# A change to a kernel

A Trainium2 kernel in Tile. Each change is traced through the code before it is run; then its result is given, and at the end why.

## The inputs

From the reference program:

~~~python
D_MODEL = 1024
BATCH = 1
SEQ = 1024
DEPTH = 1
SSM_HEADS = 16
SSM_HEAD_DIM = 64
SSM_WIDTH = SSM_HEADS * SSM_HEAD_DIM
SSM_GROUPS = 2
SSM_STATE = 128
CONV_WIDTH = 4
CHUNK = 128
CONV_DIM = SSM_WIDTH + 2 * SSM_GROUPS * SSM_STATE
ATT_HEADS = 16
ATT_HEAD_DIM = 64
ATT_WIDTH = ATT_HEADS * ATT_HEAD_DIM
Q_BLOCK = 128
MIX_WIDTH = SSM_WIDTH + ATT_WIDTH
D_FF = 4 * D_MODEL
SPLITS = [SSM_WIDTH,
          SSM_WIDTH + CONV_DIM,
          SSM_WIDTH + CONV_DIM + SSM_HEADS,
          SSM_WIDTH + CONV_DIM + SSM_HEADS + ATT_WIDTH,
          SSM_WIDTH + CONV_DIM + SSM_HEADS + 2 * ATT_WIDTH,
          SSM_WIDTH + CONV_DIM + SSM_HEADS + 3 * ATT_WIDTH]
IN_COLS = SPLITS[-1] + ATT_HEADS
DEEPNORM_ALPHA = (2.0 * DEPTH) ** 0.25
DEEPNORM_BETA = (8.0 * DEPTH) ** -0.25
LN_EPS = 1e-5
RMS_EPS = 1e-5
kernel_name = "hymba_ssd_fox_deepnorm_adaln"
_drawn_inputs = setup_inputs
def setup_inputs(seed: int = 0) -> dict:
    key = jax.random.key(seed)
    ks = jax.random.split(key, 24)
    f32 = jnp.float32
    nrm = lambda k, shape, s: jax.random.normal(k, shape, f32) * s
    dt0 = jnp.exp(jax.random.uniform(ks[6], (DEPTH, SSM_HEADS), f32,
                                     np.log(1e-3).astype(np.float32), np.log(1e-1).astype(np.float32)))
    return {
        "x": nrm(ks[0], (BATCH, SEQ, D_MODEL), 1.0),
        "c": nrm(ks[1], (BATCH, D_MODEL), 1.0),
        "w_ada": nrm(ks[2], (DEPTH, D_MODEL, 6 * D_MODEL), 0.5 * D_MODEL ** -0.5),
        "b_ada": nrm(ks[3], (DEPTH, 6 * D_MODEL), 0.01),
        "w_in": nrm(ks[4], (DEPTH, D_MODEL, IN_COLS), D_MODEL ** -0.5),
        "conv_w": nrm(ks[5], (DEPTH, CONV_WIDTH, CONV_DIM), CONV_WIDTH ** -0.5),
        "conv_b": nrm(ks[7], (DEPTH, CONV_DIM), 0.01),
        "dt_bias": dt0 + jnp.log(-jnp.expm1(-dt0)),
        "a_log": jnp.log(jax.random.uniform(ks[8], (DEPTH, SSM_HEADS), f32, 1.0, 16.0)),
        "d_skip": 1.0 + nrm(ks[9], (DEPTH, SSM_HEADS), 0.1),
        "ssm_norm_w": 1.0 + nrm(ks[10], (DEPTH, SSM_WIDTH), 0.05),
        "f_bias": jax.random.uniform(ks[11], (DEPTH, ATT_HEADS), f32, 1.0, 4.0),
        "attn_norm_w": 1.0 + nrm(ks[12], (DEPTH, ATT_WIDTH), 0.05),
        "w_out": nrm(ks[13], (DEPTH, MIX_WIDTH, D_MODEL), DEEPNORM_BETA * MIX_WIDTH ** -0.5),
        "ln1_g": 1.0 + nrm(ks[14], (DEPTH, D_MODEL), 0.05),
        "ln1_b": nrm(ks[15], (DEPTH, D_MODEL), 0.01),
        "w_ff_in": nrm(ks[16], (DEPTH, D_MODEL, D_FF), D_MODEL ** -0.5),
        "w_ff_out": nrm(ks[17], (DEPTH, D_FF, D_MODEL), DEEPNORM_BETA * D_FF ** -0.5),
        "ln2_g": 1.0 + nrm(ks[18], (DEPTH, D_MODEL), 0.05),
        "ln2_b": nrm(ks[19], (DEPTH, D_MODEL), 0.01),
    }
def setup_inputs(seed=0):
    import zlib
    import numpy as np
    out = dict(_drawn_inputs(seed))
    spreads = {}
    factors = {'b_ada': 3.593,
     'conv_b': 8.0,
     'ssm_norm_w': 3.402,
     'attn_norm_w': 3.369,
     'ln1_b': 5.587,
     'ln2_b': 5.694}
    for name, (base, spread) in spreads.items():
        noise = np.random.default_rng([zlib.crc32(name.encode()), seed]).standard_normal(out[name].shape)
        drawn = base * np.exp(spread * noise) if base else spread * noise
        out[name] = __import__('jax').numpy.asarray(drawn.astype(out[name].dtype))
    for name, factor in factors.items():
        out[name] = (out[name] * factor).astype(out[name].dtype)
    return out
~~~

## The kernel

This version passes the check below. Parts that the changes do not touch are left out, as marked.

~~~python
from contextlib import ExitStack, contextmanager
import concourse.bass as bass
import concourse.tile as tile
from concourse import mybir
from concourse.masks import make_identity
from concourse._compat import with_exitstack
F32 = mybir.dt.float32
F32R = mybir.dt.float32r
BF16 = mybir.dt.bfloat16
AF = mybir.ActivationFunctionType
ALU = mybir.AluOpType
PSUM = bass.MemoryType.PSUM
DRAM = bass.MemoryType.DRAM
P = 128
D = 1024
T = 1024
KT = D // P
TB = T // P
NH = 16
NPAIR = 8
NF = 32
ALPHA = 2.0 ** 0.25
LN_EPS = 1e-5
RMS_EPS = 1e-5
NEG = -1.0e30
TAPS = None
@with_exitstack
def layer_kernel(ctx, tc, x, xT, cols, rows3, w_ada, b_ada, w_in, w_dtf, w_out, ln_rows, w1, w2, out):
    nc = tc.nc
    def tap(name, t):
        if TAPS is not None and name in TAPS:
            shape = list(t.shape)
            o = nc.dram_tensor(f"tap_{name}", shape, F32, kind="ExternalOutput").ap()
            nc.sync.dma_start(out=o, in_=t)
    cst = ctx.enter_context(tc.tile_pool(name="cst", bufs=1))
    sb = ctx.enter_context(tc.tile_pool(name="sb", bufs=1))
    sm = ctx.enter_context(tc.tile_pool(name="sm", bufs=4))
    ps = ctx.enter_context(tc.tile_pool(name="ps", bufs=1, space=PSUM))
    dr = ctx.enter_context(tc.tile_pool(name="dr", bufs=1, space=DRAM))
    SLOTS = {"hx": 8, "qk": 8, "v": 4, "w": 3, "raw": 2, "P": 5, "pt": 4, "cum": 2, "misc": 3, "ex": 3}
    def T4(tag, name, dt=F32, shape=(P, 1024)):
        return sb.tile(list(shape), dt, name=name, tag=tag, bufs=SLOTS[tag])
    def R4(tag, name, shape=(P, 1024)):
        return T4(tag, name, F32R, shape)
    PB = {"mm": 1, "S": 2, "t": 2, "o": 1}
    def PT(tag, name, shape=(P, 512), dt=F32):
        return ps.tile(list(shape), dt, name=name, tag=tag, bufs=PB[tag])
    def mm(o, l, r, start, stop):
        nc.tensor.matmul(o, l, r, start=start, stop=stop)
    def load(o, i):
        return nc.sync.dma_start(out=o, in_=i)
    store = load
    @contextmanager
    def after(ins):
        with tc.issue_after(ins.ins):
            yield
    def split(raw, hi, lo, hi_eng="pool", scale=None, lo_eng="dve"):
        if scale is None:
            if hi_eng == "pool":
                nc.gpsimd.tensor_scalar(hi, raw, 1.0, 1.0, op0=ALU.mult, op1=ALU.mult)
            elif hi_eng == "act":
                nc.scalar.copy(hi, raw)
            else:
                nc.vector.tensor_copy(hi, raw)
            eng = nc.vector if lo_eng == "dve" else nc.gpsimd
            eng.tensor_tensor(lo, raw, hi.bitcast(F32), op=ALU.subtract)
        else:
            nc.scalar.activation(hi, raw, AF.Copy, scale=scale)
            nc.vector.scalar_tensor_tensor(lo, raw, scale, hi.bitcast(F32), op0=ALU.mult, op1=ALU.subtract)
    identf = cst.tile([P, P], F32, name="identf")
    make_identity(nc, identf)
    identb = cst.tile([P, P], BF16, name="identb")
    nc.vector.tensor_copy(identb, identf)
    ones = cst.tile([P, P], F32, name="ones")
    nc.vector.memset(ones, 1.0)
    tri = cst.tile([P, P], F32, name="tri")
    nc.gpsimd.affine_select(tri, ones, pattern=[[1, P]], compare_op=ALU.is_ge, fill=0.0, base=0,
                            channel_multiplier=-1)
    maskf = cst.tile([P, P], F32, name="maskf")
# ... lines 80 to 82 left out
    maskb = cst.tile([P, P], BF16, name="maskb")
    nc.vector.tensor_copy(maskb, maskf)
    mhalf = cst.tile([P, 8], F32, name="mhalf")
    nc.vector.memset(mhalf, -0.5)
    sgn = cst.tile([P, 32], F32, name="sgn")
    nc.vector.memset(sgn[:, :16], 1.0)
    nc.vector.memset(sgn[:, 16:], -1.0)
    col = cst.tile([P, 156], F32, name="col")
# ... lines 91 to 97 left out
    c_act = cst.tile([P, KT], F32, name="c_act")
    nc.scalar.activation(c_act, col[:, 0:8], AF.Silu)
    SH1, SC1, G1, SH2, SC2, G2 = range(6)
    mod_t = cst.tile([P, 6, KT], F32, name="mod_t")
    def ada_sum(sec, j, tag, name):
        raw = T4(tag, "raw_ada", shape=(P, KT, P))
        load(raw, w_ada[sec * 8 + j])
        nc.gpsimd.tensor_tensor(raw, raw, c_act.unsqueeze(2).broadcast_to([P, KT, P]), op=ALU.mult)
        red = sb.tile([P, P], F32, name="ada_red", tag="q2", bufs=4)
        nc.vector.tensor_reduce(red, raw.rearrange("p k c -> p c k"), axis=mybir.AxisListType.X, op=ALU.add)
        return red
    hT = []
    marks = {}
    ADA_TAGS = ["P"] * 5 + ["pt"] * 4 + ["cum"] * 2 + ["P"] * 5
    HI_DVE = 5
    PE_ADA = 2
    def h_tile(j):
# ... lines 115 to 129 left out
        t = sb.tile([P, 2, T], F32R, name="h_hl", tag="hx", bufs=SLOTS["hx"])
# ... lines 131 to 134 left out
    def ada_rest(sec, j):
# ... lines 136 to 138 left out
        if sec in (G1, G2):
            mm(pst, ones, red, True, True)
            if j == 0:
                gsum[sec] = dr.tile([P, 1024], F32, name=f"grow{sec}")
            g = sb.tile([P, P], F32, name="ada_g", tag="q2", bufs=4)
# ... lines 144 to 150 left out
    def ada_some(n):
        for g in pend:
            next(g, None)
        pend.clear()
        for _ in range(min(n, len(rest))):
            g = ada_rest(*rest.pop(0))
            next(g)
            pend.append(g)
    def w_prep(src, hi_eng="pool", tag="w"):
        raw = T4("raw", "raw_w", shape=(P, KT, P))
        ld = load(raw, src)
        w = []
        for kh in range(2):
            t = R4(tag, "w_hl", (P, 2, 4, P))
            split(raw[:, kh * 4:kh * 4 + 4, :], t[:, 0], t[:, 1], hi_eng)
            w.append(t)
        return w, ld
    def wk_(w, k):
        return w[k // 4][:, 0, k % 4, :], w[k // 4][:, 1, k % 4, :]
    def proj(w, half, M=P, o=None, tag="mm", ks=range(KT)):
        if o is None:
            o = PT(tag, "mm_ps")
        ts = slice(half * 512, half * 512 + 512)
        for k in ks:
            whi, wlo = wk_(w, k)
            mm(o[:M], whi, hT[k][0][:, ts], k == 0, False)
            mm(o[:M], whi, hT[k][1][:, ts], False, False)
            mm(o[:M], wlo, hT[k][0][:, ts], False, k == KT - 1)
        return o
    h_tile(0)
    dtf_w = T4("misc", "dtf_w", shape=(P, KT, 32))
    load(dtf_w, w_dtf)
    dtf_t = R4("misc", "dtf_hl", (P, 2, KT, 32))
    split(dtf_w, dtf_t[:, 0], dtf_t[:, 1], "dve")
    ZI, XI, QI, KI, VI = 0, 8, 20, 28, 36
    w_first = [w_prep(w_in[XI + 8], "dve")[0]]
    for j in range(1, KT):
        h_tile(j)
    row3 = cst.tile([P, 48], F32, name="row3")
    load(row3, rows3.partition_broadcast(P))
    dtfb = row3[:, 0:32]
    alog = row3[:, 32:48]
    dtf_raw = T4("misc", "dtf_raw")
    for half in range(2):
        o = proj([dtf_t[:, :, 0:4, :], dtf_t[:, :, 4:8, :]], half, 32, tag=("mm", "o")[half])
        nc.vector.tensor_copy(dtf_raw[:32, half * 512:half * 512 + 512], o[:32])
    tp = PT("t", "t_ps", (P, 8, 32))
    for b in range(TB):
        nc.tensor.transpose(tp[:, b, :], dtf_raw[:32, b * P:(b + 1) * P], identf[:32, :32])
    dtn = cst.tile([P, 8, 32], F32, name="dtn")
    nc.vector.tensor_tensor(dtn, tp, dtfb.unsqueeze(1).broadcast_to([P, 8, 32]), op=ALU.add)
    nc.vector.tensor_tensor(dtn, dtn, sgn.unsqueeze(1).broadcast_to([P, 8, 32]), op=ALU.mult)
    wk = T4("misc", "wk", shape=(P, 4, 256))
    u, s_, s2, q_ = (wk[:, i, :] for i in range(4))
    av = dtn.rearrange("p a b -> p (a b)")
# ... lines 206 to 216 left out
    nc.vector.scalar_tensor_tensor(av, q_, 2.0, u, op0=ALU.mult, op1=ALU.add)
    an = cst.tile([P, 16], F32, name="an")
    nc.scalar.activation(an, alog, AF.Exp)
    al = cst.tile([P, 8, 32], F32, name="al")
    nc.vector.tensor_scalar(an, an, -1.0, None, op0=ALU.mult)
    nc.vector.tensor_tensor(al[:, :, :16], dtn[:, :, :16], an.unsqueeze(1).broadcast_to([P, 8, 16]), op=ALU.mult)
    nc.vector.tensor_copy(al[:, :, 16:], dtn[:, :, 16:])
    cst_ps = PT("t", "cs_ps", (P, 2, 8, 32))
    csp, ttp = cst_ps[:, 0], cst_ps[:, 1]
    for o, w in ((csp, tri), (ttp, ones)):
        mm(o.rearrange("p a b -> p (a b)"), w, al.rearrange("p a b -> p (a b)"), True, True)
    cs = cst.tile([P, 8, 32], F32, name="cs")
    tot = cst.tile([P, 8, 32], F32, name="tot")
    nc.vector.tensor_copy(tot, ttp)
    nc.vector.tensor_copy(cs, csp)
    dte = cst.tile([P, 8, 16], F32, name="dte")
    nc.vector.tensor_tensor(dte, tot[:, :, :16], cs[:, :, :16], op=ALU.subtract)
    nc.scalar.activation(dte, dte, AF.Exp)
    etot = cst.tile([P, 8, 16], F32, name="etot")
    nc.scalar.activation(etot, tot[:, :, :16], AF.Exp)
    rowd = dr.tile([32, T], F32, name="rowd")
    def row_form(first):
        rows = T4("misc", "rows")
        for hb in range(2):
            rp = PT("t", "r_ps")
            for b in range(4):
                nc.tensor.transpose(rp[:16, b * P:(b + 1) * P], cs[:, hb * 4 + b, first:first + 16], identf)
            nc.vector.tensor_copy(rows[:16, hb * 512:hb * 512 + 512], rp[:16])
        load(rowd[first:first + 16, :], rows[:16])
    row_form(0)
    def forget_rows():
        off = cst.tile([P, 8, 16], F32, name="off")
        nc.vector.tensor_copy(off[:, 0, :], tot[:, 0, 16:])
        for b in range(1, 7):
            nc.vector.tensor_tensor(off[:, b, :], off[:, b - 1, :], tot[:, b, 16:], op=ALU.add)
        nc.vector.tensor_tensor(cs[:, 1:, 16:], cs[:, 1:, 16:], off[:, 0:7, :], op=ALU.add)
        row_form(16)
# ... lines 254 to 273 left out
    def z_tile(i):
        w, _ = w_prep(w_in[ZI + i])
        z = T4("qk", "z_s")
        for half in range(2):
            o = proj(w, half, tag="t")
            nc.scalar.activation(z[:, half * 512:half * 512 + 512], o, AF.Silu)
        return z
    persist = ["P", "P", "P", "P", "P", "pt"]
    CT, BN, CBM = [], [], []
    def group_prep(g):
        wb = w_first[0] if g == 0 else None
        bT = conv_tile(8 + g, "qk", "qk", wb, PT("S", "b_ps", (P, 1024)) if g == 0 else None)
        cT = conv_tile(10 + g, "qk", persist[3 * g], None, PT("S", "c_ps", (P, 1024)) if g == 0 else None)
# ... lines 287 to 295 left out
        nc.vector.tensor_tensor(cbm, cbp, tri.unsqueeze(1).broadcast_to([P, 8, P]), op=ALU.mult)
# ... lines 297 to 299 left out
    yd = dr.tile([16, P, T], F32, name="yd")
# ... lines 301 to 346 left out
    FR_AT = 0
# ... lines 348 to 350 left out
    xz = [(conv_tile(0, "qk", "qk", w_x), z_tile(0))]
    for p in range(NPAIR - 1):
        wn = w_prep(w_in[XI + p + 1])[0]
        ssd(p, *xz[p])
        xz.append((conv_tile(p + 1, "qk", "qk", wn), z_tile(p + 1)))
# ... lines 356 to 360 left out
    def qkv(p, st):
        ws = [w_prep(w_in[QI + p])]
        yield
        for n, idx, scale in (("q", KI + p, 0.125), ("k", VI + p, 1.0), ("v", None, None)):
# ... lines 365 to 372 left out
            for half in range(2):
# ... lines 374 to 378 left out
                if idx is not None:
                    e = sm.tile([P, 512], F32, name="qk_e", tag="o_half", bufs=2)
# ... lines 381 to 400 left out
    def probs(st, h, g, cum):
# ... lines 402 to 404 left out
        for i in range(2):
            tb = 2 * g + i
            W = (tb + 1) * P
# ... lines 408 to 423 left out
            m = sm.tile([P, 4], F32, name="m", tag="m", bufs=6)
# ... lines 425 to 432 left out
    def swap(st, h, g):
        q1 = st["q"][h]
        t0 = 2 * g * P
        q2 = sb.tile([P, 256], F32R, name="q2", tag="q2", bufs=4)
        store(q2[0:64, :].bitcast(F32), q1[64:128, t0:t0 + 256].bitcast(F32))
        store(q2[64:128, :].bitcast(F32), q1[0:64, t0:t0 + 256].bitcast(F32))
        st.setdefault("q2", {})[h, g] = q2
# ... lines 440 to 459 left out
    def finish(p, g, o, yT):
        gs = slice(g * 256, g * 256 + 256)
        for h in range(2):
            mine = slice(h * 64, h * 64 + 64)
            other = slice(64 - h * 64, 128 - h * 64)
            ot = sm.tile([P, 256], F32, name="o_half", tag="o_2", bufs=2)
# ... lines 466 to 473 left out
    def mod_row(sec, tag, name):
        g = T4(tag, name)
        bb = T4("v", "b_row")
        load(g, gsum[sec])
        load(bb, b_ada[sec * 1024:(sec + 1) * 1024].unsqueeze(0).broadcast_to([P, 1024]))
        nc.vector.scalar_tensor_tensor(g, g, 1.0, bb, op0=ALU.add, op1=ALU.add)
        return g
    def row(i, tag, name):
        r = T4(tag, name) if tag != "hx" else sb.tile([P, 1024], F32, name=name, tag="hx", bufs=SLOTS["hx"])
        load(r, ln_rows[i:i + 1, :].broadcast_to([P, 1024]))
        return r
    def wout_prep(k, tag):
        raw = T4("raw", "raw_o")
        load(raw, w_out[k * P:(k + 1) * P, :])
        if tag == "hx":
            t = sb.tile([P, 2, 1024], F32R, name="wo_hl", tag="hx", bufs=SLOTS["hx"])
# ... lines 490 to 499 left out
    def y_block(part, tb, rtag):
        raw = T4(rtag, "y_raw", shape=(P, KT, P))
# ... lines 502 to 509 left out
        red = sb.tile([P, P], F32, name="sq_red", tag="q2", bufs=4)
        nc.vector.tensor_reduce(red, raw.rearrange("p k t -> p t k"), axis=mybir.AxisListType.X, op=ALU.add)
        return [parts, red]
    def y_rms(y):
        o = PT("S" if "last" in marks else "t", "rms_ps", (P, 2))
        mm(o[:, 0:1], y[1], ones[:, 0:1], True, True)
        r = sm.tile([P, 2], F32, name="r_rms", tag="r_rms", bufs=4)
        nc.vector.tensor_scalar(r[:, 0:1], o[:, 0:1], 1.0 / 1024.0, RMS_EPS, op0=ALU.mult, op1=ALU.add)
        nc.gpsimd.tensor_tensor(r[:, 1:2], r[:, 0:1], mhalf[:, 0:1], op=ALU.pow)
        y[1] = r[:, 1:2]
    def out_mm(o, y, wo, half, ks):
        ds = slice(half * 512, half * 512 + 512)
        for k in ks:
            yhi, ylo = y[0][k // 4][:, 0, k % 4, :], y[0][k // 4][:, 1, k % 4, :]
            mm(o, yhi, wo[k][0][:, ds], k == 0, False)
            mm(o, yhi, wo[k][1][:, ds], False, False)
            mm(o, ylo, wo[k][0][:, ds], False, k == KT - 1)
    u0d = dr.tile([TB, P, D], F32, name="u0d")
# ... lines 528 to 533 left out
        for tb in range(TB):
# ... lines 535 to 562 left out
    PIECES = {p: (0, 3, 1, 3) for p in range(NPAIR)}
    PIECES[6] = (2, 2, 3, 1)
    PIECES[7] = (0, 1, 2, 3)
    WO_STEP = 3
    Y1_AT = 5
    SSD_AT = 3
    QK_DONE = 13
    Q_DONE = 9
    part1 = {}
    sts = [dict() for _ in range(NPAIR)]
    for i, _ in enumerate(qkv(0, sts[0])):
# ... lines 574 to 579 left out
    def start(unit):
        p, g, h = unit
        if g == 0 and h == 0:
            for hh in range(2):
                cum = T4("cum", "cumrow")
                marks["cum"] = load(cum, rowd[16 + 2 * p + hh:17 + 2 * p + hh, :].broadcast_to([P, T]))
                cums[hh] = cum
            ys[p] = T4("misc", "y_attT")
        return probs(sts[p], h, g, cums[h])
    done = {}
    def fills():
        for p in range(1, NPAIR):
            done[p] = 0
            for _ in qkv(p, sts[p]):
                done[p] += 1
                yield
            done[p] = 99
        yield from out_ssm(part1)
    fill = fills()
    def fill_to(p, count):
        while done.get(p, 0) < count:
            next(fill)
# ... lines 602 to 604 left out
    ops = None
# ... lines 606 to 614 left out
        for _ in range(PIECES[p][g]):
# ... lines 616 to 626 left out
    g2t = cst.tile([P, 8], F32, name="g2t")
    b2t = cst.tile([P, 8], F32, name="b2t")
# ... lines 629 to 631 left out
    def norm(u, o=None, act=False):
        st = sm.tile([P, 2, 6], F32, name="bn", tag="bn", bufs=2)
        mv = sm.tile([P, 4], F32, name="mv", tag="mv", bufs=2)
        for i in range(2):
            ds = slice(i * 512, i * 512 + 512)
            if o is not None:
                nc.vector.tensor_tensor(u[:, ds], u[:, ds], o[i], op=ALU.add)
            nc.vector.bn_stats(st[:, i, :], u[:, ds])
        nc.vector.bn_aggr(mv[:, 0:2], st)
        nc.vector.tensor_scalar(mv[:, 2:3], mv[:, 1:2], LN_EPS, None, op0=ALU.add)
        nc.gpsimd.tensor_tensor(mv[:, 3:4], mv[:, 2:3], mhalf[:, 0:1], op=ALU.pow)
        if act is None:
            return mv
        if act:
            nc.vector.scalar_tensor_tensor(mv[:, 2:3], mv[:, 0:1], -1.0, mv[:, 3:4], op0=ALU.mult, op1=ALU.mult)
            nc.scalar.activation(u, u, AF.Identity, bias=mv[:, 2:3], scale=mv[:, 3:4])
        else:
            nc.vector.tensor_scalar(u, u, mv[:, 0:1], mv[:, 3:4], op0=ALU.subtract, op1=ALU.mult)
    for _ in fill:
        pass
    wo = part1["wo"]
    g1row = mod_row(G1, "v", "g1row")
    x2d = dr.tile([TB, P, D], F32, name="x2d")
    def add(eng, o, a, b):
        eng.tensor_tensor(o, a, b, op=ALU.add)
    def sub(eng, o, a, b):
        eng.tensor_tensor(o, a, b, op=ALU.subtract)
    def HX(name, dt=F32, shape=(P, 4, 512)):
        return sb.tile(list(shape), dt, name=name, tag="hx", bufs=SLOTS["hx"])
    hb_hl = {o: [HX("h2_hl", F32R, (P, 2, 2, 512)) for _ in range(2)] for o in (1, 2, 3)}
    hf = [HX("h2_f") for _ in range(2)]
    t2f = [T4("ex", "h2_t2", shape=(P, 2, 512)) for _ in range(2)]
    t3f = [T4(tag, "h2_t3", shape=(P, 2, 512)) for tag in ("ex", "P")]
    def to_h2(tb, u):
        js = slice(tb % 4 * P, (tb % 4 + 1) * P)
        eng = nc.vector if tb == TB - 1 else nc.gpsimd
        hts = []
        for hb in range(2):
            tp = PT("S", "t_ps")
            for b in range(4):
                k = hb * 4 + b
                nc.tensor.transpose(tp[:, b * P:(b + 1) * P], u[:, k * P:(k + 1) * P], identf)
            if tb < 4:
                ht = hf[hb][:, :, js]
            else:
                ht = sm.tile([P, 4, P], F32, name="h2_t", tag="o_half", bufs=2)
            for b in range(4):
                k = hb * 4 + b
                nc.scalar.activation(ht[:, b, :], tp[:, b * P:(b + 1) * P], AF.Identity, bias=b2t[:, k:k + 1],
                                     scale=g2t[:, k:k + 1])
            hts.append(ht)
            o = (1, 2)[hb] if tb < 4 else (None, 3)[hb]
            if o:
                for i in range(2):
                    t = hb_hl[o][i]
                    split(ht[:, 2 * i:2 * i + 2, :], t[:, :, 0, js], t[:, :, 1, js], "act")
        if tb >= 4:
            b12, b22 = hts
            for i in range(2):
                ks = slice(2 * i, 2 * i + 2)
                t1, t4 = hf[0][:, ks, js], hf[1][:, ks, js]
                sub(eng, t1, b12[:, ks, :], t1)
                sub(eng, t3f[i][:, :, js], b22[:, ks, :], b12[:, ks, :])
                sub(eng, t2f[i][:, :, js], b22[:, ks, :], t1)
                sub(eng, t4, t4, t2f[i][:, :, js])
        store(x2d[tb], u)
    y = part1["y"]
    y_rms(y)
    before = None
    for tb in range(TB):
        ynext = y_block(1, tb + 1, "cum") if tb + 1 < TB else None
        u = T4("misc", "u1")
        load(u, u0d[tb])
        xt = T4("raw", "x_t")
        load(xt, x[tb * P:(tb + 1) * P, :])
        for half in range(2):
            ds = slice(half * 512, half * 512 + 512)
            o = PT(("mm", "o", "t", "t")[(2 * tb + half) % 4], "mm_ps")
            out_mm(o, y, wo, half, range(KT))
            if half == 1 and ynext is not None:
                y_rms(ynext)
            nc.vector.scalar_tensor_tensor(u[:, ds], o, y[1], u[:, ds], op0=ALU.mult, op1=ALU.add)
            nc.gpsimd.tensor_tensor(u[:, ds], u[:, ds], g1row[:, ds], op=ALU.mult)
            nc.vector.scalar_tensor_tensor(u[:, ds], xt[:, ds], ALPHA, u[:, ds], op0=ALU.mult, op1=ALU.add)
        norm(u)
        if before is not None:
            to_h2(*before)
        before = (tb, u)
        y = ynext
    to_h2(*before)
    NP = NF // 2
    NS = NP - 2
    DOUBLES = (2, 2, 2, 1)
    adr = [dr.tile([7, P, 2, 512], F32, name=f"ad{i}") for i in range(NS // 2)]
    adl = dr.tile([4, P, 1024], F32, name="adl")
    def hop(o, k):
        t = hb_hl[o]
        if len(t) == 2:
            return t[k // 2][:, k % 2, 0, :], t[k // 2][:, k % 2, 1, :]
        return t[k][:, 0, :], t[k][:, 1, :]
    def h_split(o, src, tags):
        hb_hl[o] = []
        for k in range(4):
            t = R4(tags[k], "h2_s", (P, 2, 512))
            split(src(k), t[:, 0, :], t[:, 1, :], "act")
            hb_hl[o].append(t)
    optags = ["P", "P", "v", "P", "w", "P", "v", "P"]
    opn = [0]
    def w1_ops(n):
        tag = ("raw", "cum")[n % 2]
        r = []
        for i in range(2):
            t = T4(tag, "raw_w", shape=(P, KT, P))
            with after(marks["y", 1, 7]):
                load(t, w1[2 * n + i])
            r.append(t)
        a11, a12, a21, a22 = r[0][:, 0:4, :], r[0][:, 4:8, :], r[1][:, 0:4, :], r[1][:, 4:8, :]
        def op(src):
            t = R4(optags[opn[0] % len(optags)], "w_op", (P, 2, 4, P))
            opn[0] += 1
            split(src, t[:, 0], t[:, 1], "act")
            return t
        yield 1, op(a11)
        yield 2, op(a12)
        s3 = sm.tile([P, 4, P], F32, name="w_s3", tag="o_half", bufs=2)
        sub(nc.gpsimd, s3, a11, a21)
        add(nc.gpsimd, a21, a21, a22)
        sub(nc.gpsimd, a11, a21, a11)
        sub(nc.gpsimd, a12, a12, a11)
        yield 5, op(a21)
        yield 6, op(a11)
        yield 4, op(a22)
        yield 7, op(s3)
        yield 3, op(a12)
    class Pair:
        def __init__(self, n):
            self.n = n
            self.w = w1_ops(n)
            if n % 2:
                xy, zv = PT("S", "f_ps", (P, 1024)), PT("S", "f_ps", (P, 1024))
                self.bank = {"X": xy[:, :512], "Y": xy[:, 512:], "Z": zv[:, :512], "V": zv[:, 512:]}
            else:
                self.bank = {b: PT(t, "f_ps") for b, t in zip("XYZV", ("mm", "o", "t", "t"))}
            self.e = [T4("ex", "f_e", shape=(P, 2, 512)) for _ in range(2)]
            self.c = HX("a_c")
            self.s = None
        def product(self, bank, first, last):
            o = self.bank[bank]
            i, w = next(self.w)
            for k in range(4):
                bhi, blo = hop(i, k)
                whi, wlo = w[:, 0, k, :], w[:, 1, k, :]
                for m, (l, r) in enumerate(((whi, bhi), (whi, blo), (wlo, bhi))):
                    nc.tensor.matmul(o, l, r, start=first and k == 0 and m == 0, stop=last and k == 3 and m == 2,
                                     skip_group_check=True)
        def run(self, steps):
            bank, (e0, e1), c = self.bank, self.e, self.c
            p1, p5, u2, u3 = e0[:, 0, :], e0[:, 1, :], e1[:, 0, :], e1[:, 1, :]
            def square(i):
                nc.vector.scalar_tensor_tensor(c[:, i, :], c[:, i, :], 0.0, c[:, i, :], op0=ALU.max, op1=ALU.mult)
            for st in steps:
                if st == 1:
                    self.product("X", True, False)
                    nc.scalar.copy(p1, bank["X"])
                elif st == 2:
                    self.product("Y", True, True)
                    add(nc.vector, c[:, 0, :], bank["Y"], p1)
                    square(0)
                elif st == 5:
                    self.product("Z", True, False)
                    nc.scalar.copy(p5, bank["Z"])
                elif st == 6:
                    self.product("X", False, False)
                    nc.scalar.copy(u2, bank["X"])
                elif st == 4:
                    self.product("V", True, True)
                elif st == 7:
                    self.product("X", False, True)
                    nc.scalar.copy(u3, bank["X"])
                    add(nc.vector, c[:, 1, :], bank["V"], u3)
                    square(1)
                    add(nc.vector, c[:, 2, :], p5, u3)
                    square(2)
                elif st == 3:
                    self.product("Z", False, True)
                    add(nc.vector, c[:, 3, :], bank["Z"], u2)
                    square(3)
                    self.out()
        def out(self):
            n, c = self.n, self.c
            if n >= NS:
                f = 2 * (n - NS)
                for i, (ff, th) in enumerate(((0, 0), (1, 0), (1, 1), (0, 1))):
                    store(adl[f + ff, :, th * 512:th * 512 + 512], c[:, i, :])
                return
            ad, at = adr[n // 2], n % 2
            store(ad[0:3, :, at, :].rearrange("o p c -> p o c"), c[:, 0:3, :])
            s, t = (T4("misc", "a_s", shape=(P, 2, 512)) for _ in range(2))
            a11, a12, a22, a21 = (c[:, i, :] for i in range(4))
            add(nc.gpsimd, s[:, 0, :], a21, a22)
            sub(nc.gpsimd, s[:, 1, :], s[:, 0, :], a11)
            store(ad[3:5, :, at, :].rearrange("o p c -> p o c"), s)
            sub(nc.gpsimd, t[:, 0, :], a11, a21)
            sub(nc.gpsimd, t[:, 1, :], a12, s[:, 1, :])
            store(ad[5:7, :, at, :].rearrange("o p c -> p o c"), t)
    ORDER = (1, 2, 5, 6, 4, 7, 3)
    first = [Pair(0), Pair(1)]
    for p in first:
        p.run(ORDER[:2])
    h_split(5, lambda k: hf[0][:, k, :], ["qk"] * 4)
    h_split(6, lambda k: t2f[k // 2][:, k % 2, :], ["qk"] * 4)
    h_split(4, lambda k: hf[1][:, k, :], ["v", "v", "w", "w"])
    h_split(7, lambda k: t3f[k // 2][:, k % 2, :], ["pt"] * 4)
    for p in first:
        p.run(ORDER[2:])
    for n in range(2, NP):
        Pair(n).run(ORDER)
    AD = {1: 0, 2: 1, 4: 2, 5: 3, 6: 4, 7: 5, 3: 6}
    wtags = ["raw", "raw", "cum", "cum", "ex", "ex", "ex", "w", "w", "w"]
    wn = [0]
    w2r = w2.rearrange("(n i p) d -> p i n d", i=2, p=P)
    def w2_double(d):
        r = {}
        for key, i, h in ((11, 0, 0), (22, 1, 1), (21, 1, 0), (12, 0, 1)):
            t = T4(wtags[wn[0] % len(wtags)], "raw_w2", shape=(P, 2, 512))
            wn[0] += 1
            with after(marks["y", 1, 7]):
                load(t, w2r[:, i, 2 * d:2 * d + 2, h * 512:h * 512 + 512])
            r[key] = t
        return r
    def pieces(r):
        yield 1, r[11]
        yield 3, r[22]
        yield 2, r[21]
        sub(nc.gpsimd, r[11], r[12], r[11])
        sub(nc.gpsimd, r[12], r[22], r[12])
        sub(nc.gpsimd, r[22], r[22], r[11])
        yield 6, r[22]
        yield 7, r[12]
        yield 5, r[11]
        sub(nc.gpsimd, r[21], r[21], r[22])
        yield 4, r[21]
    Q = {}
    atags = ["pt", "P"]
    d0 = 0
    for gi, gd in enumerate(DOUBLES):
        last = gi == len(DOUBLES) - 1
        ds_ = range(d0, d0 + gd)
        d0 += gd
        its = [pieces(w2_double(d)) for d in ds_]
        for step in range(7):
            ops = []
            for d, it in zip(ds_, its):
                i, src = next(it)
                bhl = [R4("qk", "w2_op", (P, 2, 512)) for _ in range(2)]
                split(src, bhl[0], bhl[1], "act")
                al_ = T4("v", "a_ld", shape=(P, 2, 512))
                load(al_, adr[d][AD[i]])
                ahl = [R4(t, "a_op", (P, 2, 512)) for t in atags]
                split(al_, ahl[0], ahl[1], "act")
                ops.append((ahl, bhl))
            if gi == 0:
                Q[i] = HX("q_acc")
            for jj in range(2):
                o = PT("S", "s_ps", (P, 1024))
                for h in range(2):
                    js = slice((2 * jj + h) * P, (2 * jj + h + 1) * P)
                    oh = o[:, h * 512:h * 512 + 512]
                    todo = [(l, r) for ahl, bhl in ops for n in range(2)
                            for l, r in ((ahl[0][:, n, js], bhl[0][:, n, :]), (ahl[0][:, n, js], bhl[1][:, n, :]),
                                         (ahl[1][:, n, js], bhl[0][:, n, :]))]
                    for m, (l, r) in enumerate(todo):
                        mm(oh, l, r, m == 0, m == len(todo) - 1)
                q = Q[i][:, 2 * jj:2 * jj + 2, :].rearrange("p j c -> p (j c)")
                if gi == 0:
                    nc.scalar.copy(q, o)
                else:
                    add(nc.vector, q, q, o)
            if last:
                if i == 2:
                    add(nc.vector, Q[2], Q[2], Q[1])
                elif i == 6:
                    add(nc.vector, Q[6], Q[6], Q[1])
                elif i == 7:
                    add(nc.vector, Q[7], Q[7], Q[6])
                elif i == 5:
                    add(nc.vector, Q[3], Q[3], Q[6])
                    add(nc.vector, Q[3], Q[3], Q[5])
                    add(nc.vector, Q[5], Q[5], Q[7])
                elif i == 4:
                    add(nc.vector, Q[4], Q[4], Q[7])
        if gi == 0:
            with after(marks["y", 1, 7]):
                ln1g = row(0, "misc", "ln1g")
                ln1b = row(1, "misc", "ln1b")
            nc.gpsimd.tensor_scalar(ln1g, ln1g, ALPHA, 1.0, op0=ALU.mult, op1=ALU.mult)
            nc.gpsimd.tensor_scalar(ln1b, ln1b, ALPHA, 1.0, op0=ALU.mult, op1=ALU.mult)
            resd = dr.tile([TB, P, D], F32, name="resd")
            for tb in range(TB):
                x2 = T4("misc", "x2")
                load(x2, x2d[tb])
                nc.gpsimd.tensor_tensor(x2, x2, ln1g, op=ALU.mult)
                nc.gpsimd.tensor_tensor(x2, x2, ln1b, op=ALU.add)
                store(resd[tb], x2)
        if gi == 2:
            with after(marks["y", 1, 7]):
                g2row = mod_row(G2, "misc", "g2row")
                ln2g = row(2, "misc", "ln2g")
                ln2b = row(3, "misc", "ln2b")
    fa, fw = [], []
    for i in range(4):
        al_ = T4("v", "a_ld")
        load(al_, adl[i])
        ahl = [R4(t, "a_op") for t in atags]
        split(al_, ahl[0], ahl[1], "act")
        fa.append(ahl)
        f = 2 * NS + i
        rw = T4(wtags[i], "raw_w2")
        with after(marks["y", 1, 7]):
            load(rw, w2[f * P:(f + 1) * P, :])
        nc.gpsimd.tensor_tensor(rw, rw, g2row, op=ALU.mult)
        whl = [R4("qk", "w2_op") for _ in range(2)]
        split(rw, whl[0], whl[1], "act")
        fw.append(whl)
    def norm2(us, oh):
        st = sm.tile([P, 2, 6], F32, name="bn", tag="bn", bufs=2)
        mv = sm.tile([P, 4], F32, name="mv", tag="mv", bufs=2)
        for i in range(2):
            add(nc.vector, us[i], us[i], oh[i])
            nc.vector.bn_stats(st[:, i, :], us[i])
        nc.vector.bn_aggr(mv[:, 0:2], st)
        nc.vector.tensor_scalar(mv[:, 2:3], mv[:, 1:2], LN_EPS, None, op0=ALU.add)
        nc.gpsimd.tensor_tensor(mv[:, 3:4], mv[:, 2:3], mhalf[:, 0:1], op=ALU.pow)
        return mv
    for tb in range(TB):
        us = [Q[i][:, tb % 4, :] for i in ((2, 3) if tb < 4 else (4, 5))]
        rs = T4(("w", "ex")[tb % 2], "res")
        with after(marks["y", 1, 7]):
            load(rs, resd[tb])
        for h, u in enumerate(us):
            ds = slice(h * 512, h * 512 + 512)
            nc.gpsimd.tensor_tensor(u, u, g2row[:, ds], op=ALU.mult)
            add(nc.gpsimd, u, u, rs[:, ds])
    for tb in range(TB):
        ts = slice(tb * P, (tb + 1) * P)
        us = [Q[i][:, tb % 4, :] for i in ((2, 3) if tb < 4 else (4, 5))]
        last = tb == TB - 1
        oh = [PT("S", "s_ps"), PT("S", "s_ps")]
        for half in range(2):
            ds = slice(half * 512, half * 512 + 512)
            for i in range(4):
                mm(oh[half], fa[i][0][:, ts], fw[i][0][:, ds], i == 0, False)
                mm(oh[half], fa[i][0][:, ts], fw[i][1][:, ds], False, False)
                mm(oh[half], fa[i][1][:, ts], fw[i][0][:, ds], False, i == 3)
        mv = norm2(us, oh)
        if not last:
            nc.vector.scalar_tensor_tensor(mv[:, 2:3], mv[:, 0:1], -1.0, mv[:, 3:4], op0=ALU.mult, op1=ALU.mult)
        for h, u in enumerate(us):
            ds = slice(h * 512, h * 512 + 512)
            if last:
                nc.vector.scalar_tensor_tensor(u, u, mv[:, 0:1], ln2g[:, ds], op0=ALU.subtract, op1=ALU.mult)
                nc.vector.scalar_tensor_tensor(u, u, mv[:, 3:4], ln2b[:, ds], op0=ALU.mult, op1=ALU.add)
            else:
                eng = (nc.gpsimd, nc.vector)[h]
                nc.scalar.activation(u, u, AF.Identity, bias=mv[:, 2:3], scale=mv[:, 3:4])
                eng.tensor_tensor(u, u, ln2g[:, ds], op=ALU.mult)
                eng.tensor_tensor(u, u, ln2b[:, ds], op=ALU.add)
            store(out[ts, ds], u)
_OUTS = [((1024, 1024), "float32")]
def prepare(inputs):
    import numpy as np
    n = {k: np.asarray(v) for k, v in inputs.items()}
    cc = np.ascontiguousarray
    def cols(w, first, count):
        return w[:, first:first + count * 128].reshape(8, 128, count, 128).transpose(2, 1, 0, 3)
    x = n["x"][0]
    w_in = n["w_in"][0]
    zc, xb, dtc, qc = 0, 1024, 2560, 2576
    fc = qc + 3 * 1024
    order = np.concatenate([cols(w_in, zc, 8), cols(w_in, xb, 12), cols(w_in, qc, 24)], axis=0)
    w_dtf = np.concatenate([w_in[:, dtc:dtc + 16], w_in[:, fc:fc + 16]], axis=1)
    t8 = lambda v: v.reshape(-1, 128).T
    return {
        "x": cc(x),
# ... lines 1016 to 1030 left out
def kernel(**inputs):
# ... lines 1032 to 1036 left out
    for name, a in laid.items():
        arrays[f"in_{name}_dram"] = a
        args.append(nc.dram_tensor(f"in_{name}_dram", a.shape, mybir.dt.from_np(a.dtype), kind="ExternalInput").ap())
    for i, (shape, dtype) in enumerate(_OUTS):
        args.append(nc.dram_tensor(f"out_{i}_dram", shape, F32, kind="ExternalOutput").ap())
# ... lines 1042 to 1046 left out
~~~

## The check

Each version is built for the chip and then run in the instruction-level simulator with its race detector on. The run must end, and the outputs must be finite and agree with the reference within bounds. A version can fail by a data race, a semaphore race, a deadlock, NaN or inf, wrong values, a read of memory that it has not written, or a refusal by the build. The simulator fills memory that was never written with NaN and refuses most reads of bytes that still belong to an earlier tile. Tile gives a tile its slot at its first write; tiles of one tag take their slots in the order in which the code first writes them, while other ready work may be reordered; a deadlock over slots is found when the kernel is built.

## Change 1, to the kernel above

~~~diff
--- before.py
+++ after.py
@@ -37,7 +37,7 @@
     sm = ctx.enter_context(tc.tile_pool(name="sm", bufs=4))
     ps = ctx.enter_context(tc.tile_pool(name="ps", bufs=1, space=PSUM))
     dr = ctx.enter_context(tc.tile_pool(name="dr", bufs=1, space=DRAM))
-    SLOTS = {"hx": 8, "qk": 8, "v": 4, "w": 3, "raw": 2, "P": 5, "pt": 4, "cum": 2, "misc": 3, "ex": 3}
+    SLOTS = {"hx": 8, "qk": 8, "v": 4, "w": 3, "raw": 2, "P": 5, "pt": 4, "cum": 2, "misc": 3, "ex": 2}
     def T4(tag, name, dt=F32, shape=(P, 1024)):
         return sb.tile(list(shape), dt, name=name, tag=tag, bufs=SLOTS[tag])
     def R4(tag, name, shape=(P, 1024)):
@@ -217,7 +217,7 @@
     nc.vector.scalar_tensor_tensor(av, q_, 2.0, u, op0=ALU.mult, op1=ALU.add)
     an = cst.tile([P, 16], F32, name="an")
     nc.scalar.activation(an, alog, AF.Exp)
-    al = cst.tile([P, 8, 32], F32, name="al")
+    al = T4("misc", "al", shape=(P, 8, 32))
     nc.vector.tensor_scalar(an, an, -1.0, None, op0=ALU.mult)
     nc.vector.tensor_tensor(al[:, :, :16], dtn[:, :, :16], an.unsqueeze(1).broadcast_to([P, 8, 16]), op=ALU.mult)
     nc.vector.tensor_copy(al[:, :, 16:], dtn[:, :, 16:])
@@ -660,11 +660,10 @@
         return sb.tile(list(shape), dt, name=name, tag="hx", bufs=SLOTS["hx"])
     hb_hl = {o: [HX("h2_hl", F32R, (P, 2, 2, 512)) for _ in range(2)] for o in (1, 2, 3)}
     hf = [HX("h2_f") for _ in range(2)]
-    t2f = [T4("ex", "h2_t2", shape=(P, 2, 512)) for _ in range(2)]
-    t3f = [T4(tag, "h2_t3", shape=(P, 2, 512)) for tag in ("ex", "P")]
+    t2f, t3f = (T4("ex", n, shape=(P, 4, 512)) for n in ("h2_t2", "h2_t3"))
     def to_h2(tb, u):
         js = slice(tb % 4 * P, (tb % 4 + 1) * P)
-        eng = nc.vector if tb == TB - 1 else nc.gpsimd
+        eng = nc.vector if tb >= TB - 2 else nc.gpsimd
         hts = []
         for hb in range(2):
             tp = PT("S", "t_ps")
@@ -687,13 +686,11 @@
                     split(ht[:, 2 * i:2 * i + 2, :], t[:, :, 0, js], t[:, :, 1, js], "act")
         if tb >= 4:
             b12, b22 = hts
-            for i in range(2):
-                ks = slice(2 * i, 2 * i + 2)
-                t1, t4 = hf[0][:, ks, js], hf[1][:, ks, js]
-                sub(eng, t1, b12[:, ks, :], t1)
-                sub(eng, t3f[i][:, :, js], b22[:, ks, :], b12[:, ks, :])
-                sub(eng, t2f[i][:, :, js], b22[:, ks, :], t1)
-                sub(eng, t4, t4, t2f[i][:, :, js])
+            t1, t4 = hf[0][:, :, js], hf[1][:, :, js]
+            sub(eng, t1, b12, t1)
+            sub(eng, t3f[:, :, js], b22, b12)
+            sub(eng, t2f[:, :, js], b22, t1)
+            sub(eng, t4, t4, t2f[:, :, js])
         store(x2d[tb], u)
     y = part1["y"]
     y_rms(y)
@@ -711,14 +708,13 @@
             if half == 1 and ynext is not None:
                 y_rms(ynext)
             nc.vector.scalar_tensor_tensor(u[:, ds], o, y[1], u[:, ds], op0=ALU.mult, op1=ALU.add)
-            nc.gpsimd.tensor_tensor(u[:, ds], u[:, ds], g1row[:, ds], op=ALU.mult)
+            (nc.vector if tb == TB - 1 else nc.gpsimd).tensor_tensor(u[:, ds], u[:, ds], g1row[:, ds], op=ALU.mult)
             nc.vector.scalar_tensor_tensor(u[:, ds], xt[:, ds], ALPHA, u[:, ds], op0=ALU.mult, op1=ALU.add)
         norm(u)
         if before is not None:
             to_h2(*before)
         before = (tb, u)
         y = ynext
-    to_h2(*before)
     NP = NF // 2
     NS = NP - 2
     DOUBLES = (2, 2, 2, 1)
@@ -738,16 +734,16 @@
     optags = ["P", "P", "v", "P", "w", "P", "v", "P"]
     opn = [0]
     def w1_ops(n):
-        tag = ("raw", "cum")[n % 2]
+        tags = ("v", "w") if n == 0 else (("raw", "cum")[n % 2],) * 2
         r = []
         for i in range(2):
-            t = T4(tag, "raw_w", shape=(P, KT, P))
+            t = T4(tags[i], "raw_w", shape=(P, KT, P))
             with after(marks["y", 1, 7]):
                 load(t, w1[2 * n + i])
             r.append(t)
         a11, a12, a21, a22 = r[0][:, 0:4, :], r[0][:, 4:8, :], r[1][:, 0:4, :], r[1][:, 4:8, :]
         def op(src):
-            t = R4(optags[opn[0] % len(optags)], "w_op", (P, 2, 4, P))
+            t = R4(optags[opn[0] % len(optags)] if opn[0] >= 14 else "P", "w_op", (P, 2, 4, P))
             opn[0] += 1
             split(src, t[:, 0], t[:, 1], "act")
             return t
@@ -767,12 +763,15 @@
         def __init__(self, n):
             self.n = n
             self.w = w1_ops(n)
-            if n % 2:
+            if n < 2:
+                zv = None
+                self.bank = {b: PT(t, "f_ps") for b, t in zip("XY", (("mm", "o"), ("t", "t"))[n])}
+            elif n % 2 == (n < 7):
                 xy, zv = PT("S", "f_ps", (P, 1024)), PT("S", "f_ps", (P, 1024))
                 self.bank = {"X": xy[:, :512], "Y": xy[:, 512:], "Z": zv[:, :512], "V": zv[:, 512:]}
             else:
                 self.bank = {b: PT(t, "f_ps") for b, t in zip("XYZV", ("mm", "o", "t", "t"))}
-            self.e = [T4("ex", "f_e", shape=(P, 2, 512)) for _ in range(2)]
+            self.e = T4("ex", "f_e", shape=(P, 4, 512))
             self.c = HX("a_c")
             self.s = None
         def product(self, bank, first, last):
@@ -785,8 +784,8 @@
                     nc.tensor.matmul(o, l, r, start=first and k == 0 and m == 0, stop=last and k == 3 and m == 2,
                                      skip_group_check=True)
         def run(self, steps):
-            bank, (e0, e1), c = self.bank, self.e, self.c
-            p1, p5, u2, u3 = e0[:, 0, :], e0[:, 1, :], e1[:, 0, :], e1[:, 1, :]
+            bank, c = self.bank, self.c
+            p1, p5, u2, u3 = (self.e[:, i, :] for i in range(4))
             def square(i):
                 nc.vector.scalar_tensor_tensor(c[:, i, :], c[:, i, :], 0.0, c[:, i, :], op0=ALU.max, op1=ALU.mult)
             for st in steps:
@@ -838,47 +837,62 @@
     first = [Pair(0), Pair(1)]
     for p in first:
         p.run(ORDER[:2])
+    to_h2(*before)
+    for p in first:
+        zv = PT("S", "f_ps", (P, 1024))
+        p.bank.update(Z=zv[:, :512], V=zv[:, 512:])
     h_split(5, lambda k: hf[0][:, k, :], ["qk"] * 4)
-    h_split(6, lambda k: t2f[k // 2][:, k % 2, :], ["qk"] * 4)
+    h_split(6, lambda k: t2f[:, k, :], ["qk"] * 4)
     h_split(4, lambda k: hf[1][:, k, :], ["v", "v", "w", "w"])
-    h_split(7, lambda k: t3f[k // 2][:, k % 2, :], ["pt"] * 4)
+    h_split(7, lambda k: t3f[:, k, :], ["pt"] * 4)
     for p in first:
         p.run(ORDER[2:])
     for n in range(2, NP):
         Pair(n).run(ORDER)
     AD = {1: 0, 2: 1, 4: 2, 5: 3, 6: 4, 7: 5, 3: 6}
-    wtags = ["raw", "raw", "cum", "cum", "ex", "ex", "ex", "w", "w", "w"]
+    wtags = ["raw", "raw", "cum", "cum", "w", "w", "w"]
     wn = [0]
     w2r = w2.rearrange("(n i p) d -> p i n d", i=2, p=P)
-    def w2_double(d):
+    def w2_double(d, gate):
         r = {}
-        for key, i, h in ((11, 0, 0), (22, 1, 1), (21, 1, 0), (12, 0, 1)):
-            t = T4(wtags[wn[0] % len(wtags)], "raw_w2", shape=(P, 2, 512))
-            wn[0] += 1
+        for key, i, h in ((11, 0, 0), (21, 1, 0), (22, 1, 1), (12, 0, 1)):
+            if key == 12:
+                t = T4("ex", "raw_w2", shape=(P, 2, 512))
+            else:
+                t = T4(wtags[wn[0] % len(wtags)], "raw_w2", shape=(P, 2, 512))
+                wn[0] += 1
             with after(marks["y", 1, 7]):
                 load(t, w2r[:, i, 2 * d:2 * d + 2, h * 512:h * 512 + 512])
+            if gate:
+                g = g2row[:, h * 512:h * 512 + 512].unsqueeze(1).broadcast_to([P, 2, 512])
+                nc.gpsimd.tensor_tensor(t, t, g, op=ALU.mult)
             r[key] = t
         return r
     def pieces(r):
         yield 1, r[11]
+        yield 2, r[21]
+        t2 = HX("w2_t2", F32, (P, 2, 512))
+        sub(nc.gpsimd, r[11], r[12], r[11])
+        sub(nc.gpsimd, t2, r[22], r[11])
+        yield 6, t2
+        yield 5, r[11]
+        sub(nc.gpsimd, r[12], r[22], r[12])
+        yield 7, r[12]
         yield 3, r[22]
-        yield 2, r[21]
-        sub(nc.gpsimd, r[11], r[12], r[11])
-        sub(nc.gpsimd, r[12], r[22], r[12])
-        sub(nc.gpsimd, r[22], r[22], r[11])
-        yield 6, r[22]
-        yield 7, r[12]
-        yield 5, r[11]
-        sub(nc.gpsimd, r[21], r[21], r[22])
+        sub(nc.gpsimd, r[21], r[21], t2)
         yield 4, r[21]
-    Q = {}
+    DEST = {1: 11, 2: 11, 6: 12, 5: 22, 7: 22, 3: 12, 4: 21}
+    C = {}
+    resd = dr.tile([4, P, 4, 512], F32, name="resd")
+    QUAD = (11, 12, 21, 22)
     atags = ["pt", "P"]
     d0 = 0
     for gi, gd in enumerate(DOUBLES):
         last = gi == len(DOUBLES) - 1
         ds_ = range(d0, d0 + gd)
         d0 += gd
-        its = [pieces(w2_double(d)) for d in ds_]
+        its = [pieces(w2_double(d, last)) for d in ds_]
+        xb = [PT("S", "s_ps", (P, 1024)) for _ in range(2)]
         for step in range(7):
             ops = []
             for d, it in zip(ds_, its):
@@ -890,54 +904,56 @@
                 ahl = [R4(t, "a_op", (P, 2, 512)) for t in atags]
                 split(al_, ahl[0], ahl[1], "act")
                 ops.append((ahl, bhl))
-            if gi == 0:
-                Q[i] = HX("q_acc")
-            for jj in range(2):
-                o = PT("S", "s_ps", (P, 1024))
-                for h in range(2):
-                    js = slice((2 * jj + h) * P, (2 * jj + h + 1) * P)
-                    oh = o[:, h * 512:h * 512 + 512]
-                    todo = [(l, r) for ahl, bhl in ops for n in range(2)
-                            for l, r in ((ahl[0][:, n, js], bhl[0][:, n, :]), (ahl[0][:, n, js], bhl[1][:, n, :]),
-                                         (ahl[1][:, n, js], bhl[0][:, n, :]))]
-                    for m, (l, r) in enumerate(todo):
-                        mm(oh, l, r, m == 0, m == len(todo) - 1)
-                q = Q[i][:, 2 * jj:2 * jj + 2, :].rearrange("p j c -> p (j c)")
-                if gi == 0:
-                    nc.scalar.copy(q, o)
+            if i in (2, 5):
+                yb = [PT(t, "y_ps") for t in ("mm", "o", "t", "t")]
+            q = DEST[i]
+            new = q not in C
+            if new:
+                C[q] = HX("c_acc")
+            for j in range(4):
+                js = slice(j * P, (j + 1) * P)
+                x = i in (1, 6, 7, 4)
+                oh = xb[j // 2][:, j % 2 * 512:j % 2 * 512 + 512] if x else yb[j]
+                todo = [(l, r) for ahl, bhl in ops for n in range(2)
+                        for l, r in ((ahl[0][:, n, js], bhl[0][:, n, :]), (ahl[0][:, n, js], bhl[1][:, n, :]),
+                                     (ahl[1][:, n, js], bhl[0][:, n, :]))]
+                for m, (l, r) in enumerate(todo):
+                    nc.tensor.matmul(oh, l, r, start=m == 0 and i in (1, 2, 5), stop=m == len(todo) - 1 and i in (4, 2, 3),
+                                     skip_group_check=True)
+                if x and j % 2 == 0:
+                    continue
+                src = xb[j // 2] if x else yb[j]
+                c = C[q][:, j - 1:j + 1, :].rearrange("p j c -> p (j c)") if x else C[q][:, j, :]
+                if new:
+                    nc.scalar.copy(c, src)
                 else:
-                    add(nc.vector, q, q, o)
-            if last:
-                if i == 2:
-                    add(nc.vector, Q[2], Q[2], Q[1])
-                elif i == 6:
-                    add(nc.vector, Q[6], Q[6], Q[1])
-                elif i == 7:
-                    add(nc.vector, Q[7], Q[7], Q[6])
-                elif i == 5:
-                    add(nc.vector, Q[3], Q[3], Q[6])
-                    add(nc.vector, Q[3], Q[3], Q[5])
-                    add(nc.vector, Q[5], Q[5], Q[7])
-                elif i == 4:
-                    add(nc.vector, Q[4], Q[4], Q[7])
+                    add(nc.vector, c, c, src)
         if gi == 0:
             with after(marks["y", 1, 7]):
                 ln1g = row(0, "misc", "ln1g")
                 ln1b = row(1, "misc", "ln1b")
             nc.gpsimd.tensor_scalar(ln1g, ln1g, ALPHA, 1.0, op0=ALU.mult, op1=ALU.mult)
             nc.gpsimd.tensor_scalar(ln1b, ln1b, ALPHA, 1.0, op0=ALU.mult, op1=ALU.mult)
-            resd = dr.tile([TB, P, D], F32, name="resd")
             for tb in range(TB):
                 x2 = T4("misc", "x2")
                 load(x2, x2d[tb])
                 nc.gpsimd.tensor_tensor(x2, x2, ln1g, op=ALU.mult)
                 nc.gpsimd.tensor_tensor(x2, x2, ln1b, op=ALU.add)
-                store(resd[tb], x2)
-        if gi == 2:
+                for h in range(2):
+                    store(resd[tb // 4 * 2 + h, :, tb % 4, :], x2[:, h * 512:h * 512 + 512])
+        if gi == len(DOUBLES) - 3:
             with after(marks["y", 1, 7]):
                 g2row = mod_row(G2, "misc", "g2row")
                 ln2g = row(2, "misc", "ln2g")
                 ln2b = row(3, "misc", "ln2b")
+        if gi == len(DOUBLES) - 2:
+            for q in (11, 22, 12, 21):
+                h = q % 10 - 1
+                rs = HX("res")
+                load(rs, resd[QUAD.index(q)])
+                g = g2row[:, h * 512:h * 512 + 512].unsqueeze(1).broadcast_to([P, 4, 512])
+                nc.gpsimd.tensor_tensor(C[q], C[q], g, op=ALU.mult)
+                add(nc.gpsimd, C[q], C[q], rs)
     fa, fw = [], []
     for i in range(4):
         al_ = T4("v", "a_ld")
@@ -946,7 +962,8 @@
         split(al_, ahl[0], ahl[1], "act")
         fa.append(ahl)
         f = 2 * NS + i
-        rw = T4(wtags[i], "raw_w2")
+        rw = T4(wtags[wn[0] % len(wtags)], "raw_w2")
+        wn[0] += 1
         with after(marks["y", 1, 7]):
             load(rw, w2[f * P:(f + 1) * P, :])
         nc.gpsimd.tensor_tensor(rw, rw, g2row, op=ALU.mult)
@@ -964,17 +981,8 @@
         nc.gpsimd.tensor_tensor(mv[:, 3:4], mv[:, 2:3], mhalf[:, 0:1], op=ALU.pow)
         return mv
     for tb in range(TB):
-        us = [Q[i][:, tb % 4, :] for i in ((2, 3) if tb < 4 else (4, 5))]
-        rs = T4(("w", "ex")[tb % 2], "res")
-        with after(marks["y", 1, 7]):
-            load(rs, resd[tb])
-        for h, u in enumerate(us):
-            ds = slice(h * 512, h * 512 + 512)
-            nc.gpsimd.tensor_tensor(u, u, g2row[:, ds], op=ALU.mult)
-            add(nc.gpsimd, u, u, rs[:, ds])
-    for tb in range(TB):
         ts = slice(tb * P, (tb + 1) * P)
-        us = [Q[i][:, tb % 4, :] for i in ((2, 3) if tb < 4 else (4, 5))]
+        us = [C[q][:, tb % 4, :] for q in ((11, 12) if tb < 4 else (21, 22))]
         last = tb == TB - 1
         oh = [PT("S", "s_ps"), PT("S", "s_ps")]
         for half in range(2):
~~~

### Trace

1. The hunks in order.
 - `SLOTS["ex"]` goes from 3 to 2.
 - `al` moves from `cst` to tag `misc`.
 - `t2f`, `t3f` become two `ex` tiles of (P,4,512). Block 6 of `to_h2` goes to VectorE, and the subtractions cover all four k at once.
 - The g1 multiply of block 7 goes to VectorE. `to_h2(*before)` moves behind the first two steps of Pairs 0 and 1.
 - Raw tiles of Pair 0 use `v`,`w`; the first 14 ops use `P`.
 - Pairs 0 and 1 take X,Y in mm/o and t/t, with Z,V later in `S`. The parity rule changes at n=7. `e` is one 8 KiB tile.
 - `w2_double` gets a new order and gate, and `pieces` a new order with an `hx` temporary. `C` replaces `Q`, accumulating in `xb`,`yb`. `resd` gets a new layout and the residual is folded in after gi 2. The tail reads `C`.

2. Space. `sb` tags in bytes: hx 65536, qk 32768, v 16384, w 12288, raw 8192, P 20480, pt 16384, cum 8192, misc 12288, ex 2×8192=16384, q2 4096; sum 212992. `sm`: o_half 4096, o_2 2048, small tiles 256 before padding; 219392. Printed `cst` without `al`: identf/ones/tri/maskf 2048, identb/maskb 512, mhalf 32, sgn 128, col 624, c_act 32, mod_t 192, row3 192, dtn 1024, an 64, cs/tot 2048, dte/etot 1024, off 512, g2t/b2t 64 = 8496. Total 227888 before padding against 224 KiB = 229376, at most 1488 left. The version before totals 224816, already above 208 KiB (212992), so the passing build cannot be reserving the full DMA scratch. Left-out lines may add tiles, so the total stays open. The step from 3×4096 to 2×8192, less 1024 for `al`, is a net 3072.

3. `al` in `misc` (three slots). Who holds them? First writes in order: dtf_w, dtf_hl, dtf_raw, wk, al, rows. `al` is the fifth and takes the slot of dtf_hl, last read by `proj`, earlier in the code. Its printed reads are the two matmuls `al.rearrange(...)`. `rows` then takes a slot already released. Whether a left-out line reads `al` is not visible.

4. `ex` in the early phases: any users lie in left-out lines, so two slots there cannot be traced. From `to_h2` on: t3f and t2f take both slots at tb=4.

5. Does Pair 0 deadlock on `ex`? `nc.scalar.copy(p1, bank["X"])` is the first write of `e`, and both slots are held until h_split(6) and h_split(7), which come later in code. For a cycle, those must need something behind this copy.
 - h_split(6) needs t2f complete, so `to_h2(7)`. That needs two `S` tiles (Pairs 0 and 1 hold none, Z,V coming after), two o_half tiles (s3 is created only on the third `next`), and u.
 - h_split(5) and (6) need 8 qk, h_split(7) needs 4 pt; none is held by a printed Pair.
 - h_split(4) needs v,v,w,w: raw_w of Pair 0 holds one v and one w, giving 3 of 4 and 3 of 3. That fits exactly.
 None of them waits for p1, and the scheduler may place ready work ahead. Then t2f's slot and t3f's slot serve the two `e` tiles. Pair 2's `e` follows Pair 0's last use.

6. hx at that point: hb_hl holds 6 and hf 2, so 8 of 8. Pair(0).c is first written by step 2's add, waiting on hf[0] or hf[1], freed by h_split(5)/(4). The same releases as in step 5; neither needs c.

7. `P`: ops 1,2 of both pairs make four tiles of five. t3f no longer uses P. Each op is freed by its product; X and Y products of both pairs have their own banks (mm, o, t, t). Op five starts after `to_h2(7)` and takes the fifth slot; step 6 into X waits for the p1 copy, which step 5 released. From opn 14: index 6 is v, then P,P,P,v,P, and opn 20 is w. The free w slot is Pair 0's raw tile, last read by op(a12), before Pair 2. Fits.

8. PSUM parity: n=2 small, 3 S, 4 small, 5 S, 6 small, 7 (`1 == False`) small, 8 S, 9 small, ... 14 S, 15 small. Tiles 6 and 7 only serialize. zv of Pair 0 and zv of Pair 1 are one S tile each, Z and V in separate 2 KiB banks, so `first_mm` clearing a whole bank (the Trainium skill, PSUM) does not touch the other group.

9. Operand data at the move: steps 1 and 2 read hb_hl[1], [2], written only for tb<4. hb_hl[3] and operands 4 to 7 are read in ORDER[2:], after `to_h2(7)` and h_split. Algebra per block: t1=b12−b11, t3=b22−b12, t2=b22−t1, t4=b21−t2, as before. The tiles are SBUF, legal on both engines.

10. Second product, operands. Old: 6 = b22−(b12−b11), 7 = b22−b12, 5 = b12−b11, 4 = b21−op6. New: r11 becomes b12−b11, t2=r22−r11, r12 becomes r22−r12, r22 is untouched for 3, r21−t2 for 4. Equal. `AD[i]` picks the A plane by i, so the order change carries over.

11. Accumulation, order 1,2,6,5,7,3,4. i=1: xb starts, C11=P1. i=2: yb starts, C11+=P2. i=6: xb=P1+P6, C12 new. i=5: new yb tiles start, C22=P5. i=7: xb=P1+P6+P7 added to C22. i=3: yb=P5+P3 added to C12. i=4: xb+P4 into C21. The old result was Q2=P1+P2, Q3=P3+P6+P1+P5, Q4=P4+P7+P6+P1, Q5=P5+P7+P6+P1: identical. For x, j=1 copies slice 0:2 and j=3 copies 2:4; `new` is fixed before the j loop, so both halves are copied. Each j has its own bank, so a start flag with m==0 clears only its own. Without a start at i=6 the bits remain set by i=1, hence addition; engine reads between do not change them. In gi≥1 the restart at i=1 overwrites and every output is an add: linear.

12. Gate. g2row is created at the end of gi=1, before the last group's `w2_double(d, True)`. C is multiplied by g2row and takes residuals after gi=2; gi=3 adds products of gated w2. Column halves: h=0 for keys 11,21 and h=1 for 22,12, matching the load slice. fw is gated too. Nothing is gated twice. `QUAD.index`: 11→0, 12→1, 21→2, 22→3, equal to `tb // 4 * 2 + h`. All 16 stores into `resd` come in gi 0; loads come after gi 2, ordered by Tile through the DRAM tile.

13. Slots of the tail. hx: 4 C, up to 2 t2, plus res tiles: at most 8, each releasable by earlier code. raw_w2: six per group over raw 2, cum 2, w 3; wn 0–5, 6–11, 12–17, 18–20, then 21–24 as raw, raw, cum, cum. `ex` takes two per group, freed by i=7. misc: g2row, ln2g, ln2b fill three from gi 1, and no later misc tile appears. S: xb takes two, then `oh` takes two. mm, o, t, t hold yb twice per group, the second set after the first's adds.

14. Names: `x = i in (...)` overwrites the parameter x, whose last printed read is the x_t load, earlier. `Q` has no remaining printed reader. `zv = None` for n<2 is unused.

15. Weighing. No fault follows from the printed lines. What stays open is the tight space and two `ex` slots in left-out code. The riskiest new access is the p1 copy into `ex` while t2f and t3f hold both slots; `h_split(6, lambda k: t2f[:, k, :], ["qk"] * 4)` closes it, needing nothing from that copy. The forecast is a pass, with a slot deadlock as the main alternative.

Verdict before the run: it passes the check (chance of passing: 79 in 100).

### Result

The version passed the check.

## Why change 1 passed

A near version deadlocked:

~~~text
DeadlockException: Deadlock detected!
Tile w_op_10030 (needed by I-10031, InstTensorCopy from kernel.py::62) is waiting for a slot of tag 'w' of pool 'sb' (bufs=3); all of that tag's slots are held by h2_s_10007, h2_s_10010, raw_w_9874.
Tile raw_w_10646 (needed by I-10647, InstDMACopy from kernel.py::51) is waiting for a slot of tag 'cum' of pool 'sb' (bufs=2); all of that tag's slots are held by raw_w_10366, raw_w_10368.
Tile w_s3_10403 (needed by I-10404, InstTensorTensor from kernel.py::658) is waiting for a slot of tag 'o_half' of pool 'sm' (bufs=2); all of that tag's slots are held by w_s3_10123, w_s3_10264.
[cut]
~~~

From that version to this one:

~~~diff
--- before.py
+++ after.py
@@ -744,5 +744,5 @@
         a11, a12, a21, a22 = r[0][:, 0:4, :], r[0][:, 4:8, :], r[1][:, 0:4, :], r[1][:, 4:8, :]
         def op(src):
-            t = R4(optags[opn[0] % len(optags)], "w_op", (P, 2, 4, P))
+            t = R4(optags[opn[0] % len(optags)] if opn[0] >= 14 else "P", "w_op", (P, 2, 4, P))
             opn[0] += 1
             split(src, t[:, 0], t[:, 1], "act")
~~~

The easiest place to break is tag `w`, with three slots. Pair 0 loads its second raw tile there (`tags = ("v", "w") if n == 0`), and `h_split(4, ..., ["v", "v", "w", "w"])` adds two tiles that every later pair reads through `hop`. That makes three of three.

In the near version, op number 4 takes `optags[4]`, which is "w". It is Pair 0's `yield 5, op(a21)`, and its source `a21` lies in that raw tile. The raw tile is released only after `op(a22)`, two ops later. The op therefore waits for a slot that its own source holds. The message shows this: `w_op_10030` waits while `h2_s_10007`, `h2_s_10010` and `raw_w_9874` hold the tag; the last is likely Pair 0's tile. The `cum` and `o_half` entries are later pairs, likely queued behind it.

The line that prevents it is `if opn[0] >= 14 else "P"`. All fourteen ops of Pairs 0 and 1 use the five `P` slots, each freed by its product. The next `w` op is number 20, in Pair 2, after Pair 0's raw tile is released. The deciding rule, that a slot is reused only once its holder's last reader has run, comes from the code's slot counts and the message.

On a chip. No chip run of this version is shown, and a pass in the simulator leaves that open.

The trace in hindsight. The forecast was right. Steps 5 and 7 decided it: `w` is "3 of 3" after h_split(4), and op five goes to `P`. Step 15 ranked the `ex` copy as riskiest, while the near run broke on `w`.

Step 7 is false in "Pair 0's raw tile, last read by op(a12)": the `w` tile is `r[1]`, holding `a21` and `a22`, so its last reader is `op(a22)`; `a12` lies in the `v` tile.

Step 13 is false in "six per group" and "`ex` takes two per group": the last group has one double, so three and one.

The result settles the open doubts of steps 2 to 4, the space total, `al` in `misc` and two `ex` slots; these rested on left-out lines.

To carry over. When raw tiles move into a tag that also holds long-lived operands and rotating op tiles, count the slots at the first op of that tag, and check that its own source is not one of the holders.
